# A change to a kernel

A Trainium2 kernel in raw Bass. Each change is traced through the code before it is run; then its result is given, and at the end why.

## The inputs

From the reference program:

~~~python
D_MODEL = 1024
BATCH = 1
SEQ = 512
DEPTH = 1
HEAD_DIM = 64
ATTN_SCALE = HEAD_DIM ** -0.5
SWA_Q_HEADS = 8
SWA_KV_HEADS = 2
SWA_GROUP = SWA_Q_HEADS // SWA_KV_HEADS
SWA_WINDOW = 128
SWA_BLOCK = 128
MOBA_HEADS = 8
MOBA_BLOCK = 256
MOBA_TOPK = 3
MOBA_Q_CHUNK = 32
NUM_BUCKETS = 32
MAX_EXACT = NUM_BUCKETS // 2
MAX_DISTANCE = 2048
N_ATTN_HEADS = SWA_Q_HEADS + MOBA_HEADS
SWA_Q_W = SWA_Q_HEADS * HEAD_DIM
SWA_KV_W = SWA_KV_HEADS * HEAD_DIM
MOBA_W = MOBA_HEADS * HEAD_DIM
N_BRANCHES = 2
IN_WIDTHS = (SWA_Q_W, SWA_KV_W, SWA_KV_W, MOBA_W, MOBA_W, MOBA_W, D_MODEL, D_MODEL)
IN_TOTAL = SWA_Q_W + 2 * SWA_KV_W + 3 * MOBA_W + N_BRANCHES * D_MODEL
D_FF = 4 * D_MODEL
N_MOD = 6
RMS_EPS = 1e-6
DEPTH_2 = 2
CHUNK = 64
N_A = DEPTH_2 // 2
N_B = DEPTH_2 - N_A
CONV_WIDTH = 3
N_HEADS = 16
HEAD_DIM_2 = D_MODEL // N_HEADS
D_FF_2 = -(-8 * D_MODEL // (3 * 256)) * 256
Q_BLOCK = 128
LN_EPS = 1e-5
DEEPNORM_ALPHA = (2.0 * DEPTH_2) ** 0.25
def setup_inputs(seed=0):
    out = dict(first_inputs(seed))
    for name, value in second_inputs(seed + 1).items():
        if name != "x":
            out[name + "_2"] = value
    return out
def setup_inputs(seed=0):
    import zlib
    import numpy as np
    out = dict(_drawn_inputs(seed))
    spreads = {}
    factors = {'norm1_g': 8.0,
     'norm2_g': 3.367,
     'attn_sinks': 64.0,
     'final_g': 2.922,
     'b_ada_2': 4.093,
     'w_ada_kv_2': 2.913,
     'b_ada_kv_2': 8.0,
     'w_k_2': 5.517,
     'w_f_2': 8.0,
     'b_f_2': 8.0,
     'attn_w_q_2': 5.52}
    for name, (base, spread) in spreads.items():
        noise = np.random.default_rng([zlib.crc32(name.encode()), seed]).standard_normal(out[name].shape)
        drawn = base * np.exp(spread * noise) if base else spread * noise
        out[name] = __import__('jax').numpy.asarray(drawn.astype(out[name].dtype))
    for name, factor in factors.items():
        out[name] = (out[name] * factor).astype(out[name].dtype)
    return out
~~~

## The kernel

This version passes the check below. Parts that the changes do not touch are left out, as marked.

~~~python
import math
from contextlib import ExitStack
import numpy as np
import concourse.bass as bass
from concourse import mybir
F = mybir.dt.float32
R = mybir.dt.float32r
ALU = mybir.AluOpType
ACT = mybir.ActivationFunctionType
P = 128
T = 512
D = 1024
KT = D // P
# ... lines 14 to 19 left out
NW = 2
NRAW = 2
# ... lines 22 to 31 left out
C_ID, C_ONE, C_MASK, C_HEAD = 0, 128, 256, 768
NC = 784
SKEW = P * 648
# ... lines 35 to 56 left out
        self.sem, self.n, self.at = sem, 0, {}
    def up(self, *event, by=1):
        self.n += by
        return self.also(*event, by=by)
# ... lines 61 to 66 left out
    def wait_ge(self, signal, *event):
        if self.counting:
            return
        value = signal.at[event]
        if value > self.met.get(signal.sem.name, 0):
            self.met[signal.sem.name] = value
            self.eng.wait_ge(signal.sem, value)
# ... lines 74 to 80 left out
SLOTS = []
# ... lines 82 to 93 left out
        for hf in range(2):
# ... lines 95 to 143 left out
    kind, slot = job
# ... lines 145 to 175 left out
        for _ in range(n):
# ... lines 177 to 215 left out
    for _ in units:
# ... lines 217 to 240 left out
    for name, first, hold, end, rate, nbuf in ADA_PARTS:
# ... lines 242 to 259 left out
def build(nc, a, out_t, scratch):
    with ExitStack() as ctx:
# ... lines 262 to 265 left out
        banks = ctx.enter_context(nc.psum_tensor("ps", [P, 8 * T], F))
        psum = [banks[:, T * i:T * (i + 1)] for i in range(8)]
        x_t = sb(ctx, [KT, T], F)
        raw = sb(ctx, [NRAW, 2048], F)
        WH = sb(ctx, [NW, 2048], R)
        WL = sb(ctx, [NW, 2048], R)
# ... lines 272 to 275 left out
        cst = sb(ctx, [2 * P + 16], F)
# ... lines 277 to 280 left out
        ada_mem, norm_mem = {}, {}
# ... lines 282 to 344 left out
        ident = cst[:, C_ID:C_ID + P]
        ones = cst[:, C_ONE:C_ONE + P]
# ... lines 347 to 349 left out
        col4 = cols[:, 56:64]
        X = [x_t[:, k, :] for k in range(KT)]
        HH = halves(H_t)
        hq = halves(KVt[:, 0:8192].rearrange("p (s k n) -> p s k n", s=2, k=KT))
        xf = x_t[:, :, :].rearrange("p k n -> p (k n)")
        cs_first = banks[:, T:3 * T]
        blocks = [slice(i * P, (i + 1) * P) for i in range(4)]
# ... lines 357 to 379 left out
        def slot_view(t, n):
            kt, w = SHAPE[SLOTS[n][0]]
            return t[:, n % NW, :].rearrange("p (kt n) -> p kt n", kt=kt)
        V0, V1 = 6, 12
        def head1(h):
            if h < 8:
                t, g = h % 4, h // 4
                kv = KV1[0]
                return dict(kind="swa", sink=small[:, h:h + 1], q=(Qa[:, 0, t, :], Qa[:, 1, t, :]), qt=("qa", t),
                            k=(k_view(kv)[:, 0, g, :], k_view(kv)[:, 1, g, :]), kt=("ka", g), zero=0,
                            v=lambda j: (v_view(kv)[:, 0, j, 0:P], v_view(kv)[:, 1, j, 0:P]), vt=[("va", 0)],
                            r0=64 * g, table=h, width=256)
# ... lines 392 to 426 left out
        mm, = signals("matmul_group_done")
# ... lines 428 to 432 left out
        cst_in, vec_in, sink_in, bf_in, tab_in, hot_in, wf_in = signals(
# ... lines 434 to 439 left out
        a_evac, a_hi, a_norm, a_exp, a_gate = signals("act_evacuated act_hi_half act_norm_step act_probabilities act_forget")
        d_cols, d_ada, d_lo, d_evac, x_res, d_norm, d_soft, d_fox = signals(
            "dve_columns dve_ada_sum dve_lo_half dve_evacuated residual_added dve_norm_step dve_softmax_step dve_forget")
        p_lo, p_sum, p_ew, p_x, p_zero, p_fox = signals(
# ... lines 444 to 461 left out
        def program_pe(pe, on):
            slot, freed = [0], {}
# ... lines 464 to 468 left out
            def claim(b):
                for signal, event in freed.pop(b, ()):
                    on.wait_ge(signal, *event)
            def mm3(o, wh, wl, xh, xl, first, last):
                pe.matmul(o, wh, xh, start=first, stop=False)
                pe.matmul(o, wh, xl, start=False, stop=False)
# ... lines 475 to 486 stand in the diff
                        xh, xl, ready = src(kt)
                        for signal, event in ready:
                            on.wait_ge(signal, *event)
                        if kt == 0:
                            claim(4 * bset + i)
                        c = blocks[i]
                        return mm3(psum[4 * bset + i][:, :], hi[:, kt % 4, c], lo[:, kt % 4, c], xh, xl, begin, end)
                    ks = range(4 * s, 4 * s + 4)
                    if final and last == "i":
                        for i in range(4):
                            for kt in ks:
                                ins = tile(i, kt, kt == 0, kt == ks[3])
                            ins.then_inc(mm.sem, mm.up(*key, i))
                            if i == 3:
                                mm.also("slot", n)
                            freed[4 * bset + i] = frees(i)
                            if i == 1 and mid:
                                mid()
                    else:
                        for kt in ks:
                            for i in range(4):
                                ins = tile(i, kt, kt == 0, final and kt == ks[3])
                                if final and kt == ks[3]:
                                    ins.then_inc(mm.sem, mm.up(*key, i))
                                    freed[4 * bset + i] = frees(i)
                            if kt == 0 and first:
                                first()
                        if not final:
                            ins.then_inc(mm.sem, mm.up("slot", n))
                        else:
                            mm.also("slot", n)
            def norm_shift(site, spare, signal, *event):
                claim(spare)
# ... lines 520 to 549 stand in the diff
                tok, kr = blocks[i], slice(k0, k0 + N)
                claim(bank)
                on.wait_ge(d_lo, *hd["qt"])
                on.wait_ge(d_lo, *hd["kt"])
                if st == 1 and 4 <= h < 8:
                    on.wait_ge(d_lo, "out", 1, h - 4)
# ... lines 556 to 607 left out
            def job_unit(name, n, i, u, bank, site):
                hi, lo = slot_view(WH, n), slot_view(WL, n)
# ... lines 610 to 708 left out
            mm.also("end of h1")
            for hf in range(2):
                gemm_a("w_out", 0, 512 * hf, 2, of_tile(MG, "mg"), hf, ("wo", hf),
                       lambda i, hf=hf: [(x_res, ("wo", 4 * hf + i))], "i" if hf else "k")
            norm_finish("n2", False, d_norm, "times")
# ... lines 714 to 720 stand in the diff
                           hf if end else 1 - hf, ("mo", f, hf),
                           lambda i, f=f, hf=hf: [(x_res, ("mo", f, 4 * hf + i))], "i" if hf else "k")
                mm.also("used", "act", f)
            mm.also("end of h2")
            norm_finish("n3", False, d_norm, "times")
# ... lines 726 to 732 stand in the diff
            for hf in range(2):
                gemm_a("conv_w_out_2", 0, 512 * hf, 2, of_tile(YC, "yc"), hf, ("co", hf),
                       lambda i, hf=hf: [(x_res, ("co", 4 * hf + i))])
            norm_finish("n4", True, d_norm, "times")
            at_end("pe", 4, mm)
            def ffn2(l, site, AC, h, spare):
                def act_of(n):
                    return lambda k: (AC[n % 2][:, 0, k % 4, :], AC[n % 2][:, 1, k % 4, :], [(d_lo, ("act2", l, n, k % 4))])
                for f in range(5):
                    if f == 4:
                        for w, b0, signal, what in (("gate", 0, a_evac, "gt"), ("up", 2, d_evac, "up")):
                            n = take("B", f"{w}{l}", 0, 2560)
                            slot_lo(on, n)
                            hi, lo = slot_view(WH, n), slot_view(WL, n)
# ... lines 747 to 756 left out
                        hi, lo = slot_view(WH, n), slot_view(WL, n)
                        order = [4, 5, 6, 7, 0, 1, 2, 3]
                        for kt in range(2):
                            xh, xl, ready = act_of(4)(kt)
                            for signal, event in ready:
                                on.wait_ge(signal, *event)
                            for i in range(8):
# ... lines 764 to 766 left out
                                ins = mm3(psum[order[i]][:, :], hi[:, kt, c], lo[:, kt, c], xh, xl, kt == 0, kt == 1)
                                if kt == 1:
                                    ins.then_inc(mm.sem, mm.up("dn", l, 4, i // 4, i % 4))
                                    freed[order[i]] = [(x_res, ("dn", l, 4, i))]
                        mm.also("slot", n)
# ... lines 772 to 778 stand in the diff
                               lambda i, n=n, hf=hf: [(x_res, ("dn", l, n, 4 * hf + i))], "i" if hf or f == 4 else "k")
                    mm.also("used", "act2", l, n)
            ffn2(0, "n5", AC5, "h4", 7)
            mm.also("end of h4")
            norm_finish("n5", True, d_norm, "times")
            at_end("pe", 5, mm)
            def forget():
                claim(0)
                on.wait_ge(d_lo, "wf")
                for k in range(KT):
                    on.wait_ge(d_lo, "h5", k)
                    ins = mm3(psum[0][0:16, :], wfh[:, 16 * k:16 * k + 16], wfl[:, 16 * k:16 * k + 16], HH[0][:, k, :],
                              HH[1][:, k, :], k == 0, k == 7)
                ins.then_inc(mm.sem, mm.up("forget"))
# ... lines 793 to 799 stand in the diff
                for i in range(2):
                    for u in range(8):
# ... lines 802 to 836 left out
        def places_of_values(name, bank, pair):
            vv = v_view(kv_of[name])
            src = psum[bank][:, :].rearrange("p (t n) -> p t n", t=2)
# ... lines 840 to 849 left out
        def turned_free(on, st, h, g):
            if h:
                last = {"causal": g, "swa": 2 * g + 1}[heads[st][h - 1]["kind"]]
# ... lines 853 to 865 left out
        H_FREE = {"h2": "end of h1", "h3": "end of h2", "h4": "end of h3", "h5": "end of h4"}
# ... lines 867 to 872 left out
        def program_act(act, on):
# ... lines 874 to 878 left out
                act.activation(WH[:, n % NW, :], raw[:, n % NRAW, :], ACT.Copy).then_inc(w_hi.sem, w_hi.up("slot", n))
# ... lines 880 to 884 left out
                act.activation(WH[:, n % NW, s], raw[:, n % NRAW, s], ACT.Copy).then_inc(w_hi.sem, w_hi.up("slot", n, c))
# ... lines 886 to 890 left out
            def square(site, k, signal, *event):
# ... lines 892 to 894 left out
                on.wait_ge(signal, *event)
                if k >= 3:
                    on.wait_ge(d_norm, "acc", site, k - 2)
                dst = m["sq"][(k - 1) % 2] if k else m["acc"]
# ... lines 899 to 910 stand in the diff
                act.activation(norm_mem[site]["s"], psum[spare][:, :], ACT.Copy, scale=8.0).then_inc(
                    a_norm.sem, a_norm.up(site, "shift"))
            def modulate(site, name, k, src, A, B, fold, dst):
                bufs, order = norm_buffers(site), HALVES[site]
                at = order.index((name, k))
# ... lines 916 to 929 stand in the diff
            def normed(site, name, A, B, fold, src=None):
                for k in range(KT):
                    modulate(site, name, k, src[k % 2] if src else X[k], A, B, fold, HALVES_OF.get(name, HH))
                    if name != "h5":
                        next_piece(k)
            def queries(name, t, bank, *event):
                on.wait_ge(mm, *event)
                act.activation(of_queries(name)[:, 0, t, :], psum[bank][:, :], ACT.Copy, scale=QSCALE).then_inc(
                    a_hi.sem, a_hi.up(name, t))
# ... lines 939 to 942 left out
            def evacuate(name, n, i, bank):
# ... lines 944 to 952 left out
                else:
                    kv_free(on, name)
                    on.wait_ge(mm, "job", n, i)
                    src, hi, lo = places_of_values(name, bank, i)
                    act.activation(hi, src, ACT.Copy).then_inc(a_hi.sem, a_hi.up(name, i))
            def exponentials(st, h, i):
                mx, neg, sm, es, rs = stats(h)
# ... lines 960 to 965 left out
            def attention(st, tiles_done, turns_done):
                tile, turn = tiles_done, turns_done
                for step in stage_steps[st]:
# ... lines 969 to 985 left out
                    elif what == "t":
                        h, g = step[1:]
                        src, hi, lo = weights_turned(st, h, g, 2 + turn % 2)
# ... lines 989 to 1075 left out
                    act.activation(f3_b[i], psum[i][:, :], ACT.Relu).then_inc(a_evac.sem, a_evac.up("mi", f, i))
# ... lines 1077 to 1221 left out
                    a_norm.sem, a_norm.up("n7", "scaled", k))
        def program_dve(dve, on):
# ... lines 1224 to 1227 left out
                    w_lo_d.sem, w_lo_d.up("slot", n))
# ... lines 1229 to 1259 left out
                    d_cols.sem, d_cols.up("mod", col0))
            def fold(name, A, B, v_shift, v_scale, g, b, *mod):
# ... lines 1262 to 1266 left out
                dve.scalar_tensor_tensor(out=B, in0=mod8(v_scale), scalar=1.0, in1=b, op0=ALU.add, op1=ALU.mult).then_inc(
                    d_cols.sem, d_cols.up("scale", name))
                on.wait_ge(d_cols, "scale", name)
                dve.tensor_tensor(B, B, mod8(v_shift), ALU.add).then_inc(d_cols.sem, d_cols.up("fold", name))
            def scaled_cols(name, A, B, g, b, *x_done):
                on.wait_ge(*x_done)
                dve.tensor_scalar(A, g, ALPHA, None, ALU.mult)
                dve.tensor_scalar(B, b, ALPHA, None, ALU.mult).then_inc(d_cols.sem, d_cols.up("x", name))
            def residual(k, bank, gate, mod, event, *before):
                on.wait_ge(*before)
                on.wait_ge(d_cols, "mod", mod)
# ... lines 1278 to 1283 stand in the diff
                if k > 1:
                    on.wait_ge(d_norm, "acc", site, k - 1)
                dve.tensor_tensor(m["acc"], m["acc"], m["sq"][(k - 1) % 2], ALU.add).then_inc(
                    d_norm.sem, d_norm.up("acc", site, k))
            def shift(site, *before):
                on.wait_ge(a_norm, site, "shift")
                for k in range(KT):
# ... lines 1291 to 1316 stand in the diff
                        if k >= 2:
                            on.wait_ge(a_norm, site, "mod", name, k - 2)
                        dst = tm[k % 2]
                    else:
# ... lines 1321 to 1331 stand in the diff
                    low(site, name, KT - 1)
            def low_half(lo, src, hi, *event):
                on.wait_ge(a_hi, *event)
                dve.tensor_tensor(lo, src, hi.bitcast(F), ALU.subtract).then_inc(d_lo.sem, d_lo.up(*event))
            def queries(name, t, bank):
                Q = of_queries(name)
                on.wait_ge(a_hi, name, t)
                dve.scalar_tensor_tensor(out=Q[:, 1, t, :], in0=psum[bank][:, :], scalar=QSCALE, in1=Q[:, 0, t, :].bitcast(F),
                                         op0=ALU.mult, op1=ALU.subtract).then_inc(d_lo.sem, d_lo.up(name, t))
# ... lines 1341 to 1343 left out
            def evacuate(name, i, bank):
# ... lines 1345 to 1350 left out
                else:
                    src, hi, lo = places_of_values(name, bank, i)
                    low_half(lo, src, hi, name, i)
            def score(st, h, i, bank):
                hd = heads[st][h]
                mx, neg, sm, es, rs = stats(h)
# ... lines 1357 to 1371 left out
            def normalise(st, h):
                mx, neg, sm, es, rs = stats(h)
# ... lines 1374 to 1378 left out
                dve.reciprocal(rs, sm).then_inc(d_soft.sem, d_soft.up("recip", st, h))
# ... lines 1380 to 1383 left out
            def attention(st, tiles_done, turns_done):
                tile, turn, scored = tiles_done, turns_done, 0
                for step in stage_steps[st]:
# ... lines 1387 to 1398 left out
                    elif what == "t":
                        h, g = step[1:]
                        src, hi, lo = weights_turned(st, h, g, 2 + turn % 2)
# ... lines 1402 to 1417 left out
            def two_columns(j):
# ... lines 1419 to 1422 left out
                dve.tensor_tensor(mods[:, r], mods[:, r], vec[:, r], ALU.add).then_inc(d_cols.sem, d_cols.up("mod", "scale", j))
                on.wait_ge(d_cols, "mod", "scale", j)
                dve.scalar_tensor_tensor(out=cA[:, s], in0=mods[:, r], scalar=1.0, in1=vec8("norm1_g")[:, s], op0=ALU.add,
                                         op1=ALU.mult).then_inc(d_cols.sem, d_cols.up("fold", "h1", j))
            def times(*ks):
                for k in ks:
                    dve.tensor_tensor(X[k], X[k], psum[5][:, :], ALU.mult).then_inc(d_norm.sem, d_norm.up("n1", "times", k))
            ada_sum(0)
            ada_sum(4)
# ... lines 1432 to 1438 stand in the diff
            times(2, 3)
            ada_sum(5)
# ... lines 1441 to 1459 left out
            for hf in range(2):
# ... lines 1461 to 1472 left out
                for i in range(4):
# ... lines 1474 to 1477 left out
                    dve.tensor_tensor(y_b[i % 2], psum[4 + i][:, :], sg_b[i], ALU.mult).then_inc(
# ... lines 1479 to 1483 left out
            for hf in range(2):
                if hf:
                    mod_bias(24, 16, VCOL["ada_b"] + 24)
                    fold("h2", cA, cB, 3, 4, vec8("norm2_g"), None, 24)
# ... lines 1488 to 1498 stand in the diff
            at_end("dve", 2, d_ada if ADA_REST["branch"] else d_lo)
            for f in range(8):
                end = f == 7
# ... lines 1502 to 1506 left out
                if end:
# ... lines 1508 to 1510 left out
                    dve.memset(cD, 0.0).then_inc(d_cols.sem, d_cols.up("x", "n3"))
                    fold("h3", cE, cF, V0, V0 + 1, vec8("final_g"), None, 48)
                for hf in range(2):
                    take(1)
                    if f == 0:
# ... lines 1516 to 1527 stand in the diff
            at_end("dve", 3, d_ada if ADA_REST["mlp"] else d_lo)
            for hf in range(2):
                take(2)
                if hf:
                    shift("n4", *[(p_x, "n3", k) for k in range(KT)])
                take(2)
                for i in range(4):
                    k, u, c = 4 * hf + i, u_b[i % 2], c_b[i]
                    on.wait_ge(p_ew, "rims")
                    on.wait_ge(a_evac, "gc", hf, i)
# ... lines 1538 to 1545 left out
                    for j in (1, 2):
                        on.wait_ge(d_evac, "tap", k, j - 1)
                        dve.scalar_tensor_tensor(out=c, in0=u[:, j:T + j], scalar=cw[j], in1=c, op0=ALU.mult,
                                                 op1=ALU.add).then_inc(d_evac.sem, d_evac.up("tap", k, j))
                take(2)
                for i in range(4):
# ... lines 1552 to 1554 left out
                    dve.tensor_tensor(c, psum[4 * hf + i][:, :], c, ALU.mult).then_inc(d_evac.sem, d_evac.up("gb2", hf, i))
                    low_half(YC[:, 1, k, :], c, YC[:, 0, k, :], "yc", k)
            fold("h4", cA, cB, V0 + 3, V0 + 4, vec8("ln1_g_2"), vec8("ln1_b_2"), 48)
            scaled_cols("n4", cC, cD, vec8("ln1_g_2"), vec8("ln1_b_2"), p_x, "n3", 7)
            for hf in range(2):
# ... lines 1560 to 1571 stand in the diff
            at_end("dve", 4, d_ada if ADA_REST["conv"] else d_lo)
            def ffn2(l, site, AC, f_b, mod, x_before, before):
                V = 6 + 6 * l
                def ups(n, width, bank0):
                    for i in range(width):
                        at = HIDDEN[n, i]
                        b = f_b[at % len(f_b)]
                        on.wait_ge(a_evac, "gt", l, n, i)
                        on.wait_ge(mm, "up", l, n, i)
                        if at >= len(f_b):
                            on.wait_ge(a_hi, "act2", l, *chunks()[at - len(f_b)])
                        dve.tensor_tensor(b, psum[bank0 + i][:, :], (g5_b, g7_b)[l][at % 4], ALU.mult).then_inc(
                            d_evac.sem, d_evac.up("up", l, n, i))
                        low_half(AC[n % 2][:, 1, i, :], b, AC[n % 2][:, 0, i, :], "act2", l, n, i)
                def down(n, k, bank):
                    if n == 0:
                        last = (p_x, x_before, k)
                    elif n == 5:
                        last = (d_norm, site, "shifted", k)
                    else:
                        last = (x_res, "dn", l, n - 1, k)
                    residual(k, bank, mcol(V + 5, k), mod, ("dn", l, n, k // 4, k % 4), *last).then_inc(
                        x_res.sem, x_res.up("dn", l, n, k))
                for f in range(5):
# ... lines 1596 to 1605 left out
                    if n == 5:
                        shift(site, *[(x_res, "dn", l, 4, k) for k in range(KT)])
                    take(2)
                    ups(n, 4, 4)
                    for hf in range(2):
# ... lines 1611 to 1621 stand in the diff
                g2, b2 = vec8("ln2_g_2"), vec8("ln2_b_2")
                mod_bias(144, 16, VCOL["b_ada_kv_2"])
                mod_bias(96, 48, VCOL["b_ada_2"] + 48)
                fold("hq", cA, cB, V1, V1 + 1, g2, b2, 96)
                on.wait_ge(p_x, "n4", 7)
# ... lines 1627 to 1643 left out
            dve.reciprocal(z2, z2).then_inc(d_fox.sem, d_fox.up("recip"))
# ... lines 1645 to 1660 left out
            dve.tensor_tensor_scan(fr, z2, z1, 0.0, ALU.mult, ALU.add).then_inc(d_fox.sem, d_fox.up("sums"))
            on.wait_ge(a_gate, "fhi")
            dve.tensor_tensor(z3, fr, fhi[0:16, :].bitcast(F), ALU.subtract).then_inc(d_fox.sem, d_fox.up("lo"))
# ... lines 1664 to 1666 left out
            on.wait_ge(a_gate, "bf")
            attention(2, 4, 0)
            at_end("dve", 6, d_lo)
# ... lines 1670 to 1678 stand in the diff
            shift("n6", (x_res, "op", 0), *[(keep_in, "landed")] * 7)
            for k, bank in ((1, 7), (2, 0), (3, 1)):
                project(k, bank)
            take(1)
            for k, bank in ((4, 2), (5, 4)):
                project(k, bank)
# ... lines 1685 to 1692 stand in the diff
            normed("n7", None, True, x_before=last_dn(1, "n7"))
        def program_pool(pool, on):
            slot = [0]
            def piece(n, c):
                s = slice(512 * c, 512 * c + 512)
                on.wait_ge(w_hi, "slot", n, c)
                pool.tensor_tensor(WL[:, n % NW, s], raw[:, n % NRAW, s], WH[:, n % NW, s].bitcast(F), ALU.subtract).then_inc(
                    w_lo_p.sem, w_lo_p.up("slot", n, c))
# ... lines 1701 to 1709 left out
            def ada_load(j):
# ... lines 1711 to 1713 left out
                signal = ada_landed(j)
                pool.dma_start(ada_buffer(j).rearrange("p (a k) -> p a k", a=2),
                               a[name][row:row + 256, :].rearrange("(a p) k -> p a k", p=P)).then_inc(
                    signal.sem, signal.up("landed", j, by=16))
# ... lines 1718 to 1722 left out
                    pool.tensor_tensor(d, d, X[k], ALU.add).then_inc(p_sum.sem, p_sum.up("dsum", site, k))
                else:
                    pool.tensor_copy(d, X[k]).then_inc(p_sum.sem, p_sum.up("dsum", site, k))
# ... lines 1726 to 1734 left out
            def start(st, h):
                if st == 1:
# ... lines 1737 to 1741 left out
                    src = bass.AP(tensor=skew.tensor, offset=hd["table"] * SKEW + P - 1, ap=[[pitch, P], [1, hd["width"]]])
                    signal = bias_in[h % 2]
# ... lines 1744 to 1768 left out
            pool.dma_start(cst[:, 0:2 * P], a["consts"][:, 0:2 * P]).then_inc(cst_in.sem, cst_in.up("ones", by=16))
            pool.dma_start(hmask, a["consts"][:, C_HEAD:C_HEAD + 16]).then_inc(cst_in.sem, cst_in.up("landed", by=16))
            pool.dma_start(vec[:, :], a["vecs"]).then_inc(vec_in.sem, vec_in.up("landed", by=16))
            pool.dma_start(small[:, 0:8], a["sinks"]).then_inc(sink_in.sem, sink_in.up("landed", by=16))
            pool.dma_start(small[0:16, 8:9], a["b_f"]).then_inc(bf_in.sem, bf_in.up("landed", by=16))
# ... lines 1774 to 1780 stand in the diff
                piece(0, c)
            for k in range(4):
                low(k)
# ... lines 1784 to 1790 left out
            on.wait_ge(p_lo, "h1", 7)
# ... lines 1792 to 1801 left out
                wf_in.sem, wf_in.up("landed", by=16))
# ... lines 1803 to 1814 left out
            for f in range(8):
                take(2)
                for i in range(4):
                    on.wait_ge(a_evac, "mi", f, i)
                    pool.tensor_tensor(f3_b[i], f3_b[i], f3_b[i], ALU.mult).then_inc(p_ew.sem, p_ew.up("squared", f, i))
                take(2)
            for k in range(KT):
                next_piece(k)
                rescale("n3", "h3", k, cC, cD)
            at_end("pool", 3, p_x)
            stage_end(on, 3, "pe", "act", "dve")
            for b in u_b:
# ... lines 1827 to 1833 stand in the diff
                rescale("n4", "h4", k, cC, cD)
# ... lines 1835 to 1841 stand in the diff
                next_piece(k)
            at_end("pool", 5, w_lo_p)
            take(2)
            for k in range(KT):
# ... lines 1846 to 1851 left out
            ins.then_inc(p_fox.sem, p_fox.up("ones of AF"))
            on.wait_ge(d_fox, "recip")
# ... lines 1854 to 1874 left out
            ins.then_inc(p_fox.sem, p_fox.up("ones of BF"))
            take(4)
            attention(2)
# ... lines 1878 to 1884 stand in the diff
                rescale("n6", "h6", k, cC, cD)
            at_end("pool", 7, p_x)
            ffn2(1, "n7")
        def program_sp(sp, on):
            slot = [0]
            def load(n):
                kind, w, r0, c0 = SLOTS[n]
                kt, nn = SHAPE[kind]
                signal = raw_in[n % NRAW]
# ... lines 1894 to 1897 left out
                    signal.sem, signal.up("landed", n, by=16))
            def ada_load(j):
                name, row = ADA[j][0], ADA[j][1]
                signal = ada_landed(j)
# ... lines 1902 to 1909 left out
                    signal.sem, signal.up("landed", j, by=16))
# ... lines 1911 to 1925 left out
                    x_in[hf].sem, x_in[hf].up("landed", by=16))
# ... lines 1927 to 1949 left out
                    x_in[2 + hf].sem, x_in[2 + hf].up("landed", by=16))
# ... lines 1951 to 1964 left out
            sp.dma_start(x_t[:, :, :], x_keep).then_inc(keep_in.sem, keep_in.up("landed", by=16))
# ... lines 1966 to 1976 left out
        for signal in every:
# ... lines 1978 to 1980 left out
        def _(eng):
            program_sp(eng, Waits(eng, False))
        @block.tensor
        def _(eng):
            program_pe(eng, Waits(eng, False))
        @block.scalar
        def _(eng):
            program_act(eng, Waits(eng, False))
        @block.vector
        def _(eng):
            program_dve(eng, Waits(eng, False))
        @block.gpsimd
        def _(eng):
            program_pool(eng, Waits(eng, False))
def kernel(**inputs):
# ... lines 1996 to 2031 left out
    scratch = {"table": nc.dram_tensor("bias_rows", (16, ROW), F, kind="Internal").ap(),
               "skew": nc.dram_tensor("skew", (16, SKEW), F, kind="Internal").ap(),
# ... lines 2034 to 2037 left out
~~~

## The check

Each version is built for the chip and then run in the instruction-level simulator with its race detector on. The run must end, and the outputs must be finite and agree with the reference within bounds. A version can fail by a data race, a semaphore race, a deadlock, NaN or inf, wrong values, a read of memory that it has not written, or a refusal by the build. The simulator fills memory that was never written with NaN and refuses most reads of bytes that still belong to an earlier tile.

## Change 1, to the kernel above

~~~diff
--- before.py
+++ after.py
@@ -475,12 +475,31 @@
                 return pe.matmul(o, wl, xh, start=False, stop=last)
             def of_h(site):
                 return lambda k: (HH[0][:, k, :], HH[1][:, k, :], [(lows_of(site), (site, k))])
+            def highs_first(s, n, src, bset, name):
+                hi, lo = slot_view(WH, n), slot_view(WL, n)
+                for kt in range(4):
+                    xh, xl, ready = src(kt)
+                    on.wait_ge(a_hi, name, kt)
+                    for i in range(4):
+                        if kt == 0:
+                            claim(4 * bset + i)
+                        pe.matmul(psum[4 * bset + i][:, :], hi[:, kt, blocks[i]], xh, start=kt == 0, stop=False)
+                    for i in range(4):
+                        pe.matmul(psum[4 * bset + i][:, :], lo[:, kt, blocks[i]], xh, start=False, stop=False)
+                    for signal, event in ready:
+                        on.wait_ge(signal, *event)
+                    for i in range(4):
+                        ins = pe.matmul(psum[4 * bset + i][:, :], hi[:, kt, blocks[i]], xl, start=False, stop=False)
+                ins.then_inc(mm.sem, mm.up("slot", n))
             def of_tile(t, name, *more):
                 return lambda k: (t[:, 0, k, :], t[:, 1, k, :], [(d_lo, (name, *more, k))])
-            def gemm_a(w, r0, c0, nslots, src, bset, key, frees, last="i", mid=None, first=None):
+            def gemm_a(w, r0, c0, nslots, src, bset, key, frees, last="i", mid=None, first=None, normed=None):
                 for s in range(nslots):
                     n = take("A", w, r0 + 512 * s, c0)
                     slot_lo(on, n)
+                    if normed and not s:
+                        highs_first(s, n, src, bset, normed)
+                        continue
                     hi, lo = slot_view(WH, n), slot_view(WL, n)
                     final = s == nslots - 1
                     def tile(i, kt, begin, end):
@@ -520,30 +539,47 @@
                 on.wait_ge(signal, *event)
                 pe.matmul(psum[spare][:, :], ones, X[0], start=True, stop=True).then_inc(mm.sem, mm.up(site, "shift"))
                 freed[spare] = [(a_norm, (site, "shift"))]
+            def idle_products(n):
+                claim(6)
+                for _ in range(n):
+                    pe.matmul(psum[6][:, 0:256], ident, cst[:, 0:256], start=True, stop=True)
             def norm_finish(site, layer, acc, rs_last):
                 m = norm_mem[site]
                 q, d, r = psum[3], psum[7], psum[5]
+                idle = site not in ("n1", "n7")
                 claim(3)
-                on.wait_ge(acc, "acc", site, 7)
                 if layer:
-                    on.wait_ge(p_sum, "dsum", site, 7)
-                for i, c in enumerate(blocks):
-                    ins = pe.matmul(q[:, i:i + 1], m["acc"][:, c], ones[:, 0:1], start=True, stop=True)
-                if layer:
+                    if idle:
+                        idle_products(3)
+                    on.wait_ge(acc, "dsum", site)
                     for i, c in enumerate(blocks):
                         ins = pe.matmul(q[:, 4 + i:5 + i], m["dsum"][:, c], ones[:, 0:1], start=True, stop=True)
-                ins.then_inc(mm.sem, mm.up(site, "sums"))
-                freed[3] = [(a_norm, (site, "root"))]
-                if layer:
+                    ins.then_inc(mm.sem, mm.up(site, "means"))
+                    on.wait_ge(acc, "acc", site, 7)
+                    for i, c in enumerate(blocks):
+                        ins = pe.matmul(q[:, i:i + 1], m["acc"][:, c], ones[:, 0:1], start=True, stop=True)
+                    ins.then_inc(mm.sem, mm.up(site, "sums"))
                     claim(7)
                     pe.matmul(d[:, :], ones, m["dsum"], start=True, stop=True).then_inc(mm.sem, mm.up(site, "mean"))
                     freed[7] = [(d_norm, (site, "centred", 7))]
+                else:
+                    if idle:
+                        idle_products(3)
+                    on.wait_ge(acc, "acc", site, 7)
+                    for i, c in enumerate(blocks):
+                        ins = pe.matmul(q[:, i:i + 1], m["acc"][:, c], ones[:, 0:1], start=True, stop=True)
+                    ins.then_inc(mm.sem, mm.up(site, "sums"))
+                    if idle:
+                        idle_products(2)
+                freed[3] = [(a_norm, (site, "root"))]
                 claim(5)
+                on.wait_ge(d_norm, site, "recip")
                 for i, c in enumerate(blocks):
-                    on.wait_ge(d_norm, site, "diag", i)
-                    ins = pe.matmul(r[:, c], ones, m["rs"][:, c], start=True, stop=True)
+                    ins = pe.matmul(r[:, c], col4[:, i:i + 1].broadcast_to([P, P]), ident, start=True, stop=True)
                 ins.then_inc(mm.sem, mm.up(site, "rs"))
                 freed[5] = [(d_norm, (site, rs_last, 7))]
+                if idle:
+                    idle_products(4)
             def score(st, h, i, bank):
                 hd = heads[st][h]
                 k0, _, N = score_span(hd, i)
@@ -714,7 +750,8 @@
             at_end("pe", 2, mm)
             for f in range(8):
                 end = f == 7
-                gemm_a("w_mlp_in", 0, 512 * f, 2, of_h("h2"), 0, ("mi", f), lambda i, f=f: [(a_evac, ("mi", f, i))])
+                gemm_a("w_mlp_in", 0, 512 * f, 2, of_h("h2"), 0, ("mi", f), lambda i, f=f: [(a_evac, ("mi", f, i))],
+                       normed=None if f else "h2")
                 for hf in range(2):
                     gemm_a("w_mlp_out", 512 * f, 512 * hf, 1,
                            lambda k, f=f: (AC3[f % 2][:, 0, k % 4, :], AC3[f % 2][:, 1, k % 4, :], [(d_lo, ("act", f, k % 4))]),
@@ -726,7 +763,7 @@
             at_end("pe", 3, mm)
             for hf in range(2):
                 gemm_a("conv_w_in_2", 0, 1024 + 512 * hf, 2, of_h("h3"), hf, ("gc", hf), lambda i, hf=hf: [(a_evac, ("gc", hf, i))],
-                       mid=(lambda: norm_shift("n4", 3, p_x, "n3", 0)) if hf else None)
+                       normed=None if hf else "h3", mid=(lambda: norm_shift("n4", 3, p_x, "n3", 0)) if hf else None)
                 gemm_a("conv_w_in_2", 0, 2048 + 512 * hf, 2, of_h("h3"), 1 - hf, ("cv", hf), lambda i, hf=hf: [(d_evac, ("cv", hf, i))])
                 gemm_a("conv_w_in_2", 0, 512 * hf, 2, of_h("h3"), hf, ("gb2", hf), lambda i, hf=hf: [(d_evac, ("gb2", hf, i))])
             mm.also("end of h3")
@@ -772,7 +809,7 @@
                         mm.also("used", "act2", l, 4)
                     n = f + (f == 4)
                     gemm_a(f"gate{l}", 0, 512 * f, 2, of_h(h), 0, ("gt", l, n), lambda i, n=n: [(a_evac, ("gt", l, n, i))],
-                           mid=(lambda: norm_shift(site, spare, x_res, "dn", l, 4, 0)) if f == 4 else None)
+                           normed=None if f else h, mid=(lambda: norm_shift(site, spare, x_res, "dn", l, 4, 0)) if f == 4 else None)
                     gemm_a(f"up{l}", 0, 512 * f, 2, of_h(h), 1, ("up", l, n), lambda i, n=n: [(d_evac, ("up", l, n, i))])
                     for hf in range(2):
                         gemm_a(f"down{l}", 512 * f, 512 * hf, 1, act_of(n), hf, ("dn", l, n, hf),
@@ -793,7 +830,8 @@
                 freed[0] = [(a_gate, ("logit",))]
             for hf in range(2):
                 gemm_a("attn_w_q_2", 0, 512 * hf, 2, lambda k: (hq[0][:, k, :], hq[1][:, k, :], [(d_lo, ("hq", k))]), hf,
-                       ("q2", hf), lambda i, hf=hf: [(d_lo, ("q2", 4 * hf + i))], first=forget if hf else None)
+                       ("q2", hf), lambda i, hf=hf: [(d_lo, ("q2", 4 * hf + i))], first=forget if hf else None,
+                       normed=None if hf else "hq")
             at_end("pe", "q", mm)
             for c, name in enumerate(("fk0", "fv0")):
                 n = take("B", "w_k_2" if c == 0 else "w_v_2", 0, 0)
@@ -899,12 +937,13 @@
                 act.activation(dst, X[k], ACT.Square).then_inc(a_norm.sem, a_norm.up(site, "sq", k))
             def root(site, layer, eps):
                 v, q = col4[:, 0:4], psum[3]
-                on.wait_ge(mm, site, "sums")
                 if layer:
+                    on.wait_ge(mm, site, "means")
                     act.activation(col4[:, 4:8], q[:, 4:8], ACT.Square).then_inc(a_norm.sem, a_norm.up(site, "squared"))
                     on.wait_ge(d_norm, site, "var")
                     act.activation(v, v, ACT.Sqrt, bias=eps).then_inc(a_norm.sem, a_norm.up(site, "root"))
                 else:
+                    on.wait_ge(mm, site, "sums")
                     act.activation(v, q[:, 0:4], ACT.Sqrt, bias=eps).then_inc(a_norm.sem, a_norm.up(site, "root"))
             def shift(site, spare):
                 on.wait_ge(mm, site, "shift")
@@ -916,14 +955,14 @@
                 b = bufs[at % len(bufs)]
                 on.wait_ge(d_cols, *fold)
                 on.wait_ge(d_norm, site, "times", k)
+                if name in H_FREE:
+                    on.wait_ge(mm, H_FREE[name])
+                act.activation(dst[0][:, k, :], src, ACT.Identity, bias=B[:, k:k + 1], scale=A[:, k:k + 1]).then_inc(
+                    a_hi.sem, a_hi.up(name, k))
                 if at >= len(bufs):
                     on.wait_ge(lows_of(name), *order[at - len(bufs)])
                 act.activation(b, src, ACT.Identity, bias=B[:, k:k + 1], scale=A[:, k:k + 1]).then_inc(
                     a_norm.sem, a_norm.up(site, "mod", name, k))
-                on.wait_ge(a_norm, site, "mod", name, k)
-                if name in H_FREE:
-                    on.wait_ge(mm, H_FREE[name])
-                act.activation(dst[0][:, k, :], b, ACT.Copy).then_inc(a_hi.sem, a_hi.up(name, k))
             def next_piece(k):
                 if slot[0] + 1 in PIECED and 1 <= k <= 4:
                     piece(slot[0] + 1, k - 1)
@@ -1278,6 +1317,11 @@
                 on.wait_ge(mm, *event)
                 return dve.scalar_tensor_tensor(out=X[k], in0=psum[bank][:, :], scalar=gate, in1=X[k], op0=ALU.mult,
                                                 op1=ALU.add)
+            def sum7(site, *event):
+                d = norm_mem[site]["dsum"]
+                on.wait_ge(x_res, *event)
+                on.wait_ge(p_sum, "dsum", site, 6)
+                dve.tensor_tensor(d, d, X[7], ALU.add).then_inc(d_norm.sem, d_norm.up("dsum", site))
             def add(site, k):
                 m = norm_mem[site]
                 on.wait_ge(a_norm, site, "sq", k)
@@ -1291,26 +1335,30 @@
                     on.wait_ge(*before[k])
                     dve.tensor_tensor(X[k], X[k], norm_mem[site]["s"], ALU.subtract).then_inc(
                         d_norm.sem, d_norm.up(site, "shifted", k))
-            def diagonal(site, layer):
-                v, dg = col4[:, 0:4], norm_mem[site]["rs"]
+            def roots(site, layer):
+                v = col4[:, 0:4]
                 if layer:
                     on.wait_ge(a_norm, site, "squared")
+                    on.wait_ge(mm, site, "sums")
                     dve.tensor_tensor(v, psum[3][:, 0:4], col4[:, 4:8], ALU.subtract).then_inc(
                         d_norm.sem, d_norm.up(site, "var"))
                 on.wait_ge(a_norm, site, "root")
                 dve.reciprocal(v, v).then_inc(d_norm.sem, d_norm.up(site, "recip"))
-                on.wait_ge(d_norm, site, "recip")
-                on.wait_ge(cst_in, "landed")
-                for i, c in enumerate(blocks):
-                    dve.tensor_scalar(dg[:, c], ident, v[:, i:i + 1], float(D), ALU.mult, ALU.mult).then_inc(
-                        d_norm.sem, d_norm.up(site, "diag", i))
             def low(site, name, k):
                 bufs, order = norm_buffers(site), HALVES[site]
                 b, dst = bufs[order.index((name, k)) % len(bufs)], HALVES_OF.get(name, HH)
-                on.wait_ge(a_hi, name, k)
+                on.wait_ge(a_norm, site, "mod", name, k)
                 dve.tensor_tensor(dst[1][:, k, :], b, dst[0][:, k, :].bitcast(F), ALU.subtract).then_inc(
                     d_lo.sem, d_lo.up(name, k))
             def normed(site, name, layer=False, tm=None, x_before=None):
+                def centre(k):
+                    on.wait_ge(mm, site, "mean")
+                    on.wait_ge(*x_before(k))
+                    dve.tensor_tensor(X[k], X[k], psum[7][:, :], ALU.subtract).then_inc(
+                        d_norm.sem, d_norm.up(site, "centred", k))
+                if layer:
+                    for k in range(3):
+                        centre(k)
                 on.wait_ge(mm, site, "rs")
                 for k in range(KT):
                     if tm:
@@ -1321,11 +1369,11 @@
                         dst = X[k]
                         on.wait_ge(*x_before(k))
                     if layer:
-                        dve.tensor_tensor(X[k], X[k], psum[7][:, :], ALU.subtract).then_inc(
-                            d_norm.sem, d_norm.up(site, "centred", k))
                         on.wait_ge(d_norm, site, "centred", k)
                     dve.tensor_tensor(dst, X[k], psum[5][:, :], ALU.mult).then_inc(
                         d_norm.sem, d_norm.up(site, "times", k))
+                    if layer and k + 3 < KT:
+                        centre(k + 3)
                     if name and k:
                         low(site, name, k - 1)
                 if name:
@@ -1432,7 +1480,7 @@
             two_columns(0)
             for k in range(1, KT):
                 add("n1", k)
-            diagonal("n1", False)
+            roots("n1", False)
             on.wait_ge(mm, "n1", "rs")
             times(0, 1)
             ada_sum(1)
@@ -1488,11 +1536,13 @@
                 take(2)
                 for i in range(4):
                     k = 4 * hf + i
+                    if k == 7:
+                        add("n2", 6)
                     residual(k, k, mcol(2, k), 16, ("wo", hf, i), x_in[2 + hf], "landed").then_inc(x_res.sem, x_res.up("wo", k))
-                    if k >= 2:
+                    if 2 <= k < 7:
                         add("n2", k - 1)
             add("n2", 7)
-            diagonal("n2", False)
+            roots("n2", False)
             normed("n2", "h2", tm=norm_mem["n2"]["tm"])
             for j in ADA_REST["branch"]:
                 ada_sum(j)
@@ -1516,12 +1566,14 @@
                         mod_bias(40 + 4 * hf, 4, VCOL["ada_b"] + 40 + 4 * hf)
                     for i in range(4):
                         k = 4 * hf + i
+                        if end and k == 7:
+                            add("n3", 6)
                         residual(k, 4 * (hf if end else 1 - hf) + i, mcol(5, k), 40 + 4 * hf, ("mo", f, hf, i), x_res,
                                  *(("mo", f - 1, k) if f else ("wo", k))).then_inc(x_res.sem, x_res.up("mo", f, k))
-                        if end and k >= 2:
+                        if end and 2 <= k < 7:
                             add("n3", k - 1)
             add("n3", 7)
-            diagonal("n3", False)
+            roots("n3", False)
             normed("n3", "h3", x_before=lambda k: (x_res, "mo", 7, k))
             for j in ADA_REST["mlp"]:
                 ada_sum(j)
@@ -1560,12 +1612,15 @@
                 take(2)
                 for i in range(4):
                     k = 4 * hf + i
+                    if k == 7:
+                        add("n4", 6)
                     residual(k, k, mcol(V0 + 2, k), 48, ("co", hf, i), d_norm, "n4", "shifted", k).then_inc(
                         x_res.sem, x_res.up("co", k))
-                    if k >= 2:
+                    if 2 <= k < 7:
                         add("n4", k - 1)
+            sum7("n4", "co", 7)
             add("n4", 7)
-            diagonal("n4", True)
+            roots("n4", True)
             normed("n4", "h4", True, x_before=lambda k: (x_res, "co", k))
             for j in ADA_REST["conv"]:
                 ada_sum(j)
@@ -1611,11 +1666,14 @@
                         take(1)
                         for i in range(4):
                             k = 4 * hf + i
+                            if n == 5 and k == 7:
+                                add(site, 6)
                             down(n, k, k)
-                            if n == 5 and k >= 2:
+                            if n == 5 and 2 <= k < 7:
                                 add(site, k - 1)
+                sum7(site, "dn", l, 5, 7)
                 add(site, 7)
-                diagonal(site, True)
+                roots(site, True)
             def last_dn(l, site):
                 return lambda k: (x_res, "dn", l, 5, k)
             def fox_cols():
@@ -1670,9 +1728,11 @@
             fold("h6", cA, cB, V1 + 3, V1 + 4, vec8("ln1_g_2", 1), vec8("ln1_b_2", 1), 96)
             scaled_cols("n6", cC, cD, vec8("ln1_g_2", 1), vec8("ln1_b_2", 1), p_x, "n5", 7)
             def project(k, bank):
+                if k == 7:
+                    add("n6", 6)
                 residual(k, bank, mcol(V1 + 2, k), 96, ("op", k),
                          *((d_norm, "n6", "shifted", k) if k else (keep_in, "landed"))).then_inc(x_res.sem, x_res.up("op", k))
-                if k >= 2:
+                if 2 <= k < 7:
                     add("n6", k - 1)
             project(0, 6)
             take(1)
@@ -1685,8 +1745,9 @@
             take(1)
             for k, bank in ((6, 6), (7, 0)):
                 project(k, bank)
+            sum7("n6", "op", 7)
             add("n6", 7)
-            diagonal("n6", True)
+            roots("n6", True)
             normed("n6", "h6", True, x_before=lambda k: (x_res, "op", k) if k else (d_norm, "n6", "shifted", 0))
             at_end("dve", 7, d_lo)
             ffn2(1, "n7", AC7, f7_b, 96, "n6", lambda: None)
@@ -1774,7 +1835,7 @@
             pool.dma_start(tb33[0:32, :], a["rel_bias"]).then_inc(tab_in.sem, tab_in.up("landed", by=16))
             pool.dma_start(hot[0:33, :], a["hot"]).then_inc(hot_in.sem, hot_in.up("landed", by=16))
             def low(k):
-                on.wait_ge(a_hi, "h1", k)
+                on.wait_ge(a_norm, "n1", "mod", "h1", k)
                 pool.tensor_tensor(HH[1][:, k, :], norm_buffers("n1")[k % 2], HH[0][:, k, :].bitcast(F), ALU.subtract).then_inc(
                     p_lo.sem, p_lo.up("h1", k))
             for c in range(4):
@@ -1827,7 +1888,7 @@
                 ins = pool.memset(b[:, 0:2], 0.0)
             ins.then_inc(p_ew.sem, p_ew.up("rims"))
             take(16)
-            for k in range(KT):
+            for k in range(7):
                 total("n4", k, x_res, "co", k)
             for k in range(KT):
                 next_piece(k)
@@ -1835,7 +1896,7 @@
             at_end("pool", 4, p_x)
             def ffn2(l, site):
                 take(33)
-                for k in range(KT):
+                for k in range(7):
                     total(site, k, x_res, "dn", l, 5, k)
             ffn2(0, "n5")
             for k in range(KT):
@@ -1878,7 +1939,7 @@
             at_end("pool", 6, p_fox)
             take(3)
             total("n6", 0, d_norm, "n6", "shifted", 0)
-            for k in range(1, KT):
+            for k in range(1, 7):
                 total("n6", k, x_res, "op", k)
             for k in range(KT):
                 next_piece(k)
~~~

### Trace

1. The hunks in diff order.
 - `highs_first` and `gemm_a(normed=)`: PE order for slot 0, banks 0-3, `a_hi`, `mm "slot"`.
 - `idle_products`: fp32 products into bank 6.
 - `norm_finish`: `means` (bank 3, columns 4-7) now comes before `sums` (bank 3, columns 0-3). `rs` is made from `col4` and `ident`.
 - Calls with `normed` for h2, h3, h4/h6 and hq.
 - ACT `root` waits for `means`. `modulate` writes the high half first, then the buffer.
 - DVE `sum7`, `roots`, `low`, `centre`; `add(..., 6)` moves before residual 7.
 - Pool `low` waits on `a_norm`; `total` runs only for k=0..6.

2. `highs_first`, first trip kt=0: it waits for `a_hi (name, 0)`, claims banks 0-3, and issues four hi·xh with `start=True`. It then issues four lo·xh, waits for the low half, and issues four hi·xl. At kt=1..3 `start` is False. Slot s=1 goes through the old path with kt=4..7, so `begin` (kt==0) is False and the group continues to its stop. Each bank holds one open group, so no `first_mm` clears another group's partial sum. All `normed` calls have bset 0. `slot_lo(on, n)` covers the weights. `ins.then_inc(mm.sem, mm.up("slot", n))` sits on the last product, and the Trainium skill's TensorE page says MATMULs complete in program order, so the slot is not released early. `first=forget` occurs only at hf=1, where `normed` is None. This closes.

3. `modulate`: could the low half read an unwritten `dst[0]`? ACT issues the `dst[0]` activation with `a_hi`, then `b` with `a_norm "mod"`. `low` waits for "mod", the later one on a FIFO engine. `scaled_cols` likewise has an uncounted write ahead of the counted one. The high write still follows `H_FREE` and `times`, and `b` still waits for the lows of its earlier user. `tm` reuse waits for `a_norm ... "mod"`, now the second and last reader of `tm`. `rescale` on Pool overwrites X[k]; if it waited on `a_hi` the second ACT read would be exposed, but its wait is left out, so nothing is concluded.

4. `idle_products`: who last read bank 6? At n2 `freed[6]` is `x_res ("wo", 6)`, at n4 `("co", 6)`, at n5 `("dn", 0, 5, 6)`. `claim(6)` waits for it. DVE meets x_res 6 before acc 7 and before `dsum`, so there is no cycle. Later users of bank 6 are TensorE writes in queue order. `ident` is in the same DMA as `ones`. n6's frees are left out. Closed for the printed sites.

5. `rs`: out[m, n] = sum over p of col4[p, i] · ident[p, n] = col4[n, i]. The earlier form multiplied by D against `ones`; `scale=8.0` and the old `float(D)` agree with `ones` holding 1/D. So the value is the reciprocal root either way. The stationary operand is `[P, P]` with a zero element step, partitions from dim 0; the Trainium skill does not say a zero step there is refused. PE waits for `d_norm recip`, which covers the four columns. Values close.

6. The order of `add`: at k=6, residual 6 then add 5; at k=7, add 6 then residual 7; then add 7. Accumulations stay 1..7. ACT's square 6 needs x_res 6 and acc 4, both earlier. No deadlock. `project` runs 6 and then 7, the same.

7. `sum7`: it waits for `x_res 7` and `p_sum dsum 6`, adds X[7] to the sum, and raises `d_norm ("dsum", site)`. Pool stops at k=6, so there is no second writer. PE waits for `acc "dsum"` with acc = `d_norm` at n4 and n5. Pool's `total` needs only x_res 0..6, already issued. Closed.

8. `centre(k)` for k=0..2 before `rs`: might X[k] still be read by ACT's square or Pool's total? It waits for `mm "mean"`, which PE issues after acc 7 (so after all the squares) and after `dsum` (so after all totals). Trip k=0: centre 3 follows times 0; trip 4: centre 7 follows times 4; trips 5-7 add none. All eight are centred, and bank 7's free event `centred 7` exists. Closed.

9. Bank 3 in a layer norm, n4 for instance. PE: four matmuls to `q[:, 4 + i:5 + i]`, `mm.up(site, "means")`, then `on.wait_ge(acc, "acc", site, 7)`, then four matmuls to `q[:, i:i + 1]`. ACT: `on.wait_ge(mm, site, "means")`, then `act.activation(col4[:, 4:8], q[:, 4:8], ACT.Square)`. Does anything order that ACT read with the second set of PE writes? PE waits only for `d_norm acc 7`. DVE raises it in `add("n4", 7)`, which waits for ACT's square 7 and acc 6. The `a_norm "squared"` event is awaited first in `roots`, after `add(site, 7)`. So no path leads from the ACT read to the `sums` matmuls, nor the reverse.

10. Are the two accesses in conflict? The columns differ (4-7 against 0-3), so no byte is shared and the values are sound: the `sums` matmuls clear written-bits, not data, and nothing accumulates. The bank and all four quadrants are the same, though. The Trainium skill's PSUM page says a TensorE write and a ScalarE read on one bank × quadrant at once raise a collision, disjoint columns included, and asks for guarding by bank. Before the change ACT waited for `sums`, after all eight matmuls, so this pair was ordered.

11. Does timing keep them apart? After `dsum`, DVE has `add(site, 7)`, a 512-column fp32 addition, before acc 7. PE does four one-column matmuls and ACT a four-column read meanwhile. On many schedules ACT ends first, but the order can differ. A happens-before check by bank flags this on every schedule, one by bytes would not.

12. DVE `roots`: it waits for `squared` and `sums` before reading `psum[3][:, 0:4]`, so DVE does not meet PE or ACT in bank 3. `freed[3]` is `root`, later than both readers. The removed `cst_in "landed"` wait on DVE goes with the removed `ident` read; any later DVE read of constants is left out.

13. The forecast: the arithmetic, counts and frees close, and no cycle was found. One fault stands: at n4 first, the ACT square of `means` and the PE `sums` writes share bank 3 with no ordering. It is a bank conflict rather than a byte overlap, so a pass remains possible if only bytes or actual overlap in time are judged. The forecast is a race through a PSUM bank conflict.

Verdict before the run: it fails with a data race (chance of passing: 42 in 100).

### Result

The version failed with a data race.

~~~text
PsumBankConflict: PSUM bank conflict (core 0): Activation READ(ps) and the earlier PE WRITE(ps) both use PSUM bank 3, partitions 0-31, and nothing orders them: the earlier instruction is PE instruction #4184 and engine Activation is only synchronized with PE instructions through #4180.
Prior Instruction I-5184 :  PE Matmult out=[dt.float32@ps_set+1539:[[4096, 128], [1, 1]]] in=[dt.float32@t10_set+128:[[272, 128], [1, 1]], dt.float32@t68_set+384:[[512, 128], [1, 128]]] start_tensor_calc=True stop_tensor_calc=True tile_size=(128, 128) tile_position=(0, 0)  update:S[matmul_group_done]++1
Current Instruction I-11599 : ACT Activation wait:S[matmul_group_done]>=394 out=[dt.float32@t11_set+60:[[64, 128], [1, 4]]] in=[dt.float32@ps_set+1540:[[4096, 128], [1, 4]], 0, 1, 0] func=ActivationFunctionType.Square  update:S[act_norm_step]++1
~~~

## Trying a fix

Step 9 found it: `means` and `sums` share bank 3. PE #4184 is the fourth `sums` product (offset 1539, column 3); the Activation reads from 1540, column 4, knowing PE only through #4180. PE must await `a_norm` `"squared"` before the `sums` writes.

~~~diff
--- before.py
+++ after.py
@@ -556,4 +556,5 @@
                         ins = pe.matmul(q[:, 4 + i:5 + i], m["dsum"][:, c], ones[:, 0:1], start=True, stop=True)
                     ins.then_inc(mm.sem, mm.up(site, "means"))
+                    on.wait_ge(a_norm, site, "squared")
                     on.wait_ge(acc, "acc", site, 7)
                     for i, c in enumerate(blocks):
~~~

The square waits only for `means`, which PE has already issued, so the new PE wait adds no cycle in the printed lines and orders the ACT read before all four `sums` writes. The shared helper covers every layer norm. DVE still reads after `sums`, and `freed[3]` stays `root`. The remaining risk is a later fault the first one hid: the second ACT read of X[k] against `rescale`, or reused norm memory at n5 to n7. Chance of passing: 82 in 100.

The patched version passed the check.

The pass confirms that awaiting `"squared"` orders the ACT read before the `sums` writes and that the wait closes no cycle; the patched version was not run on a chip. It cures the fault. It gives up the overlap of the four `sums` products with ACT's square in each layer norm, while the early `means` and their early square stay. The risks named in the forecast, `rescale` and reused norm memory, did not show.

## Why change 1 failed

The deciding rule, from the page that step 10 cites, is that accesses of two engines to one bank and quadrant must be ordered even at disjoint columns. Before the change ACT waited for "sums", raised after all eight matmuls. A chip can be harmed: that page gives `PSUM_COLLISION` and wrong read data when the accesses overlap in time.

The trace in hindsight. Steps 9 and 10 decided it and hold. The doubt raised in step 11 and left open in step 13 is settled: the checker judges by bank and order, and the message says that nothing orders the two accesses. Step 3's `rescale` and step 4's n6 frees rested on left-out lines; the patched version, which keeps those lines, passed in the simulator. Step 5's zero-step stationary operand was accepted by the build.

To carry over. When a change lets one engine read part of a PSUM bank earlier than before, check that every access by another engine to the same bank and quadrant is ordered with that read, even when the columns differ.
